# A change to a kernel

A Trainium2 kernel in Tile. Each change is traced through the code before it is run; then its result is given, and at the end why.

## The inputs

From the reference program:

~~~python
D_MODEL = 1024
BATCH = 1
SEQ = 512
DEPTH = 1
EPS = 1e-6
GLA_HEADS = 4
GLA_HDK = 48
GLA_HDV = 96
GLA_DK = GLA_HEADS * GLA_HDK
GLA_DV = GLA_HEADS * GLA_HDV
GLA_LR = 16
GLA_TAU = 16.0
GLA_CHUNK = 64
SB_HEADS = 6
SB_HD = 64
SB_W = SB_HEADS * SB_HD
SB_BLOCK = 128
POOL_WINDOWS = (2, 4, 8, 16)
POOL_GROUPS = 4
POOL_GC = 64
POOL_W = POOL_GROUPS * POOL_GC
POOL_MAX = 16
D_MIX = GLA_DV + SB_W + POOL_W
PROJ_SIZES = (GLA_DK, GLA_DK, GLA_DV, GLA_DV, GLA_LR, SB_W, SB_W, SB_W, POOL_W)
D_PROJ = GLA_DK * 2 + GLA_DV * 2 + GLA_LR + SB_W * 3 + POOL_W
MOE_GROUPS = 4
MOE_EPG = 8
N_EXPERTS = MOE_GROUPS * MOE_EPG
MOE_TOPK = 2
D_EXPERT = 256
PLE_DIM = 256
kernel_name = "hybrid_gla_stickbreak_pool_hmoe"
_drawn_inputs = setup_inputs
def setup_inputs(seed: int = 0) -> dict:
    key = jax.random.key(seed)
    ks = jax.random.split(key, 24)
    L, D = DEPTH, D_MODEL
    nrm = lambda k, shape, s: jax.random.normal(k, shape, jnp.float32) * s
    gain = lambda k, shape: 1.0 + 0.02 * jax.random.normal(k, shape, jnp.float32)
    return {
        "x": nrm(ks[0], (BATCH, SEQ, D), 1.0),
        "p": nrm(ks[1], (DEPTH, BATCH, SEQ, PLE_DIM), 1.0),
        "norm1_g": gain(ks[2], (L, D)),
        "w_in": nrm(ks[3], (L, D, D_PROJ), D ** -0.5),
        "gla_w_lr2": nrm(ks[4], (L, GLA_LR, GLA_DK), GLA_LR ** -0.5),
        "gla_b_lr": nrm(ks[5], (L, GLA_DK), 0.1),
        "gla_norm_g": gain(ks[6], (L, GLA_HDV)),
        "pool_w": nrm(ks[7], (L, POOL_GROUPS, POOL_GC, POOL_GC), POOL_GC ** -0.5),
        "pool_scale": gain(ks[8], (L, POOL_W)),
        "w_out": nrm(ks[9], (L, D_MIX, D), D_MIX ** -0.5),
        "norm2_g": gain(ks[10], (L, D)),
        "router_group_w": nrm(ks[11], (L, D, MOE_GROUPS), D ** -0.5),
        "router_group_b": nrm(ks[12], (L, MOE_GROUPS), 0.01),
        "router_exp_w": nrm(ks[13], (L, D, N_EXPERTS), D ** -0.5),
        "router_exp_b": nrm(ks[14], (L, N_EXPERTS), 0.01),
        "exp_w_gate": nrm(ks[15], (L, N_EXPERTS, D, D_EXPERT), D ** -0.5),
        "exp_w_up": nrm(ks[16], (L, N_EXPERTS, D, D_EXPERT), D ** -0.5),
        "exp_w_down": nrm(ks[17], (L, N_EXPERTS, D_EXPERT, D), D_EXPERT ** -0.5),
        "ple_norm_g": gain(ks[18], (L, D)),
        "ple_gate_w": nrm(ks[19], (L, D, D), D ** -0.5),
        "ple_gate_b": nrm(ks[20], (L, D), 0.01),
        "ple_proj_w": nrm(ks[21], (L, PLE_DIM, D), PLE_DIM ** -0.5),
        "final_norm_g": gain(ks[22], (D,)),
    }
def setup_inputs(seed=0):
    import zlib
    import numpy as np
    out = dict(_drawn_inputs(seed))
    spreads = {}
    factors = {'gla_norm_g': 14.157,
     'pool_scale': 11.63,
     'router_group_b': 8.0,
     'router_exp_b': 18.707,
     'ple_norm_g': 64.0,
     'ple_gate_b': 64.0,
     'final_norm_g': 8.01,
     'norm2_g': 4.388}
    for name, (base, spread) in spreads.items():
        noise = np.random.default_rng([zlib.crc32(name.encode()), seed]).standard_normal(out[name].shape)
        drawn = base * np.exp(spread * noise) if base else spread * noise
        out[name] = __import__('jax').numpy.asarray(drawn.astype(out[name].dtype))
    for name, factor in factors.items():
        out[name] = (out[name] * factor).astype(out[name].dtype)
    return out
~~~

## The kernel

This version passes the check below. Parts that the changes do not touch are left out, as marked.

~~~python
from contextlib import ExitStack, nullcontext
import concourse.bass as bass
import concourse.tile as tile
from concourse import mybir
from concourse._compat import with_exitstack
F32 = mybir.dt.float32
F32R = mybir.dt.float32r
BF = mybir.dt.bfloat16
I32 = mybir.dt.int32
U32 = mybir.dt.uint32
U8 = mybir.dt.uint8
AF = mybir.ActivationFunctionType
ALU = mybir.AluOpType
PSUM = bass.MemoryType.PSUM
P = 128
S = 512
D = 1024
NT = S // P
KC = D // P
EPS = 1e-6
NWP = 5
WO_EARLY = (4, 5, 6, 7)
WO_LATE = (3, 0, 1, 2)
W_IN = (384, 400, 384, 384, 256, 384, 384)
FILL = (8, 3, 0, 1, 0, 1, 0, 1, 0, 1, 1, 1, 4, 2, 2, 2, 9)
PLE = (2, 1, 2, 3, 1, 2)
AHEAD = 3
NR, NL = 4, 9
CLEAR = (7, 8, 9, 10)
CAP = 64
def bcast(ap, parts=P):
    return bass.AP(tensor=ap.tensor, offset=ap.offset, ap=[[0, parts]] + [list(a) for a in ap.ap])
class Banks:
    USES = {"pj": (0, 1, 2), "z": (3, 4, 5, 6), "po": (7,),
            "pe": (0, 1, 2), "gu": (0, 1), "dn": (2, 3), "sc": (4, 5), "s4": (4, 5, 2, 3), "pg": (0, 1, 2, 3),
            "xt": (6,), "ht": (7,)}
    def __init__(self, pool):
        self.pool, self.n = pool, {}
    def __call__(self, name, use):
        i = self.n[use] = self.n.get(use, -1) + 1
        banks = self.USES[use]
        return self.pool.tile([P, 512], F32, name=name, tag=f"b{banks[i % len(banks)]}")
def rsqrt_cols(nc, pool, ms, n, tag, K):
    r = pool.tile([P, n], F32, name=tag, tag=tag, bufs=2)
    nc.gpsimd.tensor_tensor(r, ms, K["mhalf"][:, :n], ALU.pow)
    return r
def split(nc, h, l, src):
    nc.scalar.activation(h, src, AF.Copy)
    nc.vector.tensor_tensor(l, src, h.bitcast(F32), ALU.subtract)
def out_proj(nc, K, mixh, mixl, hf, t, ks):
    p = K["ps"]("po", "pj")
    n = 0
    ts_, hs = slice(t * P, (t + 1) * P), slice(hf * 512, hf * 512 + 512)
    for i, k in enumerate(ks):
        for a, b in ((mixh, 0), (mixh, 1), (mixl, 0)):
            nc.tensor.matmul(p, a[k][:, ts_], K["wo"][k][:, b, hs], start=(n == 0), stop=(n == 3 * len(ks) - 1))
            n += 1
        if i < len(ks) - 1:
            yield
    y = K["h1"][t][:, hs]
    nc.vector.tensor_tensor(y, y, p, ALU.add)
    yield
def mixers(ctx, tc, A, K, dbg):
    nc = tc.nc
    V, SC, PE, G = nc.vector, nc.scalar, nc.tensor, nc.gpsimd
    ident, mix, ps = K["ident"], K["mix"], K["ps"]
    sv = mix.tile([P, NT, 512], F32, name="sv", tag="m0")[:, :, :384]
    chunk = {}
    for i, js in ((3, (2, 3)), (1, (4, 5)), (2, (6, 7))):
        m = mix.tile([P, len(js), 2, S], F32R, name="mx", tag=f"m{i}")
# ... lines 71 to 75 left out
    pp = pctx.enter_context(tc.tile_pool(name="proj", bufs=1, side="left"))
    gectx = ExitStack()
    ge = gectx.enter_context(tc.tile_pool(name="ge", bufs=1, side="right"))
    gqT = ge.tile([P, 2, S], F32, name="gqT")
    gkT = ge.tile([P, 2, S], F32, name="gkT")
    gv = ge.tile([P, NT, 384], F32, name="gv")
    gs = ge.tile([P, NT, 384], F32, name="gs")
    sp = ge.tile([P, NT, 256], F32, name="sp")
    ntri = ge.tile([P, P], F32R, name="ntri")
    nones = ge.tile([P, P], F32R, name="nones")
    cum = ge.tile([P, P], F32R, name="cum")
    mask = ge.tile([P, 64], F32, name="mask")
    wlr2 = ge.tile([P, 256], F32, name="wlr2")
    wpool = ge.tile([P, 2, P], F32, name="wpool")
    pcol = ge.tile([P, 5], F32, name="pcol")
    pcorr = ge.tile([P, 2, 16], F32, name="pcorr")
    gng = ge.tile([P, 384], F32, name="gng")
    sbctx = ExitStack()
    sb = sbctx.enter_context(tc.tile_pool(name="sb", bufs=1, side="right"))
    half = lambda name: sb.tile([P, 16 + S], F32, name=name, tag="half", bufs=4)
    sqk = {}
    skl = K["eu"].tile([P, 3, S], F32R, name="skl", tag="u7")
    en = [0]
    def e_tile():
        n, en[0] = en[0] % 6, en[0] + 1
        return (gs, gv)[n // 3].rearrange("p t n -> p (t n)")[:, 512 * (n % 3):512 * (n % 3) + 512]
    def pj():
        return ps("pj", "pj")
    def pz():
        return ps("z", "z")
    xh = [pp.tile([P, S], F32R, name=f"xh{i}") for i in range(KC)]
    xl = [pp.tile([P, S], F32R, name=f"xl{i}") for i in range(KC)]
    g1 = pp.tile([P, KC], F32, name="g1")
    nc.scalar.dma_start(g1, A["norm1_g"])
    wp = []
    zeros = K["eu"].tile([P, 2048], F32, name="zero", tag="u6")
    G.memset(zeros[:, 256:], 0.0)
    def load_w(upto):
        with tc.high_priority() if len(wp) > 3 else nullcontext():
            while len(wp) < min(upto, 28):
                j, k0 = len(wp) // 4, 2 * (len(wp) % 4)
                raw = pp.tile([P, 2, 400], F32, name="wraw", tag="wraw", bufs=3)[:, :, :W_IN[j]]
                got = nc.sync.dma_start(raw, A["w_in"][j][:, k0:k0 + 2, :W_IN[j]])
                if len(wp) in CLEAR:
                    n = 256 * CLEAR.index(len(wp))
                    with tc.issue_after(got.ins):
                        nc.sync.dma_start(K["yd"][n:n + 256, :].rearrange("(p a) n -> p (a n)", a=2), zeros)
                w = pp.tile([P, 2, 2, 400], F32R, name="wp", tag="wp", bufs=NWP)[:, :, :, :W_IN[j]]
                split(nc, w[:, 0], w[:, 1], raw)
                wp.append(w)
    def piece(j, k):
        load_w(4 * j + k // 2 + NWP)
        w = wp[4 * j + k // 2]
        return w[:, 0, k % 2], w[:, 1, k % 2]
    xr = []
    for k in range(KC):
        tag, n = ("half", 4) if k < 7 else ("a", 2)
        xr.append(e_tile() if k < 3 else sb.tile([P, S], F32, name="xr", tag=tag, bufs=n))
        ld = nc.sync.dma_start(xr[k], A["xT"][k])
        if k % 2 == 0:
            load_w(k // 2 + 1)
        SC.activation(xh[k], xr[k], AF.Copy, scale=g1[:, k:k + 1])
        V.scalar_tensor_tensor(xl[k], xr[k], g1[:, k:k + 1], xh[k].bitcast(F32), ALU.mult, ALU.subtract)
    for k in range(KC):
        SC.activation(xr[k], xr[k], AF.Square)
        if k > 1:
            (G if k % 2 else V).tensor_tensor(xr[k % 2], xr[k % 2], xr[k], ALU.add)
    V.tensor_tensor(xr[0], xr[0], xr[1], ALU.add)
    with tc.issue_after(ld.ins):
        nc.sync.dma_start(ident, A["ident"])
        tri = sb.tile([P, 1280], F32, name="tri", tag="tl", bufs=2)[:, :256]
# ... lines 147 to 153 left out
    onec = pp.tile([P, 1], F32, name="onec")
    V.memset(onec, 1.0)
    ms = pp.tile([P, NT], F32, name="ms")
    rs = pp.tile([P, NT], F32, name="rs")
    R = pp.tile([P, S], F32, name="R")
    def warm(n):
        V.memset(zeros[:, :256], 0.0)
        z = zeros.bitcast(BF)[:, :512]
        p = pj()
        for _ in range(n):
            PE.matmul(p, z[:, :P], z, start=True, stop=True)
    def rms_cols():
        pm = ps("pm", "po")
        for t in range(NT):
            PE.matmul(pm[:, t:t + 1], xr[0][:, t * P:(t + 1) * P], onec, start=True, stop=True)
        V.tensor_scalar(ms, pm[:, :NT], 1.0 / D, EPS, ALU.mult, ALU.add)
        G.tensor_tensor(rs, ms, K["mhalf"][:, :NT], ALU.pow)
    def rms_row():
        pr = ps("pr", "po")
        for t in range(NT):
            PE.transpose(pr[:, t * P:(t + 1) * P], rs[:, t:t + 1].to_broadcast([P, P]), ident)
        SC.activation(R, pr, AF.Copy)
    def proj_T(j, blocks, at={}):
        p = [pj() for _ in blocks]
# ... lines 178 to 185 left out
        def rest():
            for (_, out, scale), q in zip(blocks, p):
                if isinstance(out, list):
                    for i, o in enumerate(out):
                        V.tensor_tensor(o, q[64 * i:64 * i + 64], R[64 * i:64 * i + 64], ALU.mult)
                elif scale is None:
                    V.tensor_tensor(out, q, R, ALU.mult)
                else:
                    V.scalar_tensor_tensor(out, q, scale, R, ALU.mult, ALU.mult)
        return rest
    def proj_tok(j, out, at={}, lr=None):
        p = [pz() if j == 1 else pj() for _ in range(3)] + [ps("po", "po") if j == 6 else pz()]
        n = 0
        for k in range(KC):
# ... lines 200 to 205 left out
        for t in range(NT):
            SC.activation(out[:, t, :], p[t][:, :384], AF.Copy, scale=rs[:, t:t + 1])
            if lr is not None:
                SC.activation(lr[:, t, :16], p[t][:, 384:400], AF.Copy, scale=rs[:, t:t + 1])
    off = {2: 0, 3: 256, 1: 384, 0: 768}
    def sb_head(h, out):
# ... lines 212 to 214 left out
        th = sb.tile([P, 1280], F32R, name="th", tag="th", bufs=2)
        tl = sb.tile([P, 1280], F32R, name="tl", tag="tl", bufs=2)
        a = out[i0] = sb.tile([P, 1280], F32, name="a", tag="a", bufs=2)
        below = None
        def parts(o, n, t):
            V.tensor_copy(th[:, o:o + n], t[:, :n])
            V.tensor_tensor(tl[:, o:o + n], t[:, :n], th[:, o:o + n].bitcast(F32), ALU.subtract)
        for blocks in ((2, 3), (1,), (0,)):
            z = ps("z", "z")
            base = off[blocks[0]]
            n = sum(S - b * P for b in blocks)
            for i, b in enumerate(blocks):
                o = off[b] - base
# ... lines 228 to 236 left out
            SC.activation(e[:, :n], z[:, :n], AF.Abs)
            SC.activation(e[:, :n], e[:, :n], AF.Exp, scale=-1.0)
            SC.activation(e[:, :n], e[:, :n], AF.Ln, bias=1.0)
            V.scalar_tensor_tensor(tt[:, :n], z[:, :n], 0.0, e[:, :n], ALU.max, ALU.add)
# ... lines 241 to 276 left out
    def pool_mix(c, u):
        w = [sb.tile([P, 1280], F32, name="pw", tag=("a", "tl")[c], bufs=2)[:, :16 + S] for _ in range(2)]
        cur = u
        steps = (1, 2) if c == 0 else (1, 2, 4, 8)
# ... lines 281 to 293 left out
        SC.activation(y, p, AF.Copy, scale=pcol[:, 2 + c:3 + c])
        split(nc, mixh[6 + c], mixl[6 + c], y)
    def log_sigmoid(out, x, tmp):
        SC.activation(tmp, x, AF.Abs)
        SC.activation(tmp, tmp, AF.Exp, scale=-1.0)
        SC.activation(tmp, tmp, AF.Ln, bias=1.0)
        V.scalar_tensor_tensor(out, x, 0.0, tmp, ALU.min, ALU.subtract)
    def gate_decay():
        for t in range(NT):
            p = pz()[:, :256]
            r = slice(32 * t, 32 * t + 32)
            PE.matmul(p, lrT[r], wlr2[r], start=True, stop=True)
            log_sigmoid(sp[:, t], p, e_tile()[:, :256])
    def gate_silu(t):
        tmp, sig = (gl.tile([P, 384], F32, name=n, tag=n, bufs=2) for n in ("tmp", "sig"))
        log_sigmoid(sig, gs[:, t, :], tmp)
        SC.activation(sig, sig, AF.Exp)
        G.tensor_tensor(gs[:, t, :], gs[:, t, :], gng, ALU.mult)
        G.tensor_tensor(gs[:, t, :], gs[:, t, :], sig, ALU.mult)
    def qk(j, *which, at={}):
        src = [half("sq")[:, :S] for _ in which]
        out = proj_T(j, [(i, x, 0.125 if kind == "q" else None) for x, (i, kind, c) in zip(src, which)], at)
        def rest():
            out()
            for x, (i, kind, c) in zip(src, which):
                if c not in sqk:
                    sqk[c] = K["eu"].tile([P, 4, S], F32R, name="sqk", tag=f"u{4 + c}")
# ... lines 321 to 365 left out
    for k in WO_EARLY:
        w = K["wo"][k] = K["eu"].tile([P, 2, D], F32R, name="wo", tag=f"u{k}")
        for hf in range(2):
            raw = pp.tile([P, 2, 400], F32, name="wraw", tag="wraw", bufs=3).rearrange("p k n -> p (k n)")[:, :512]
# ... lines 370 to 374 left out
    hp = ctx.enter_context(tc.tile_pool(name="hp", bufs=1, side="left"))
    h1 = K["h1"] = [hp.tile([P, D], F32, name=f"h1_{t}") for t in range(NT)]
# ... lines 377 to 379 left out
    def fill(n):
        for _ in range(n):
            next(parts, None)
    gctx = ExitStack()
    gl = gctx.enter_context(tc.tile_pool(name="gl", bufs=1, side="right"))
    E1 = gl.tile([P, 2, S], F32, name="E1")
    spl, sph = (gl.tile([P, NT, 256], F32R, name="sp2", tag=tag) for tag in ("E2", "E3"))
    kot = sp
    spf = sp.rearrange("p t n -> p (t n)")
    att = [gl.tile([P, NT, 64], F32, name=f"att{h}") for h in range(4)]
    ST = mix.tile([P, 2, 7, 96], F32, name="ST", tag="m0")
    o = gv
    oms = gl.tile([P, NT, 4], F32, name="oms")
# ... lines 393 to 395 left out
    for t in range(NT):
        SC.activation(sph[:, t], sp[:, t], AF.Copy)
        V.tensor_tensor(spl[:, t], sp[:, t], sph[:, t].bitcast(F32), ALU.subtract)
    chunks = lambda a: a.rearrange("p (n s) -> p n s", s=64)
    hv = lambda a: a.rearrange("p (h v) -> p h v", h=4)
    pe = ExitStack()
    pe.enter_context(tc.manual_schedule(engines={mybir.EngineType.PE}))
    cums = []
    for c in range(2):
        p = pz()
        for t in range(NT):
            for x in (sph, spl):
                PE.matmul(p[:, t * P:(t + 1) * P], x[:, t, c * P:(c + 1) * P], cum, start=(x is sph), stop=(x is spl))
        cums.append(p)
    E2, E3 = (gl.tile([P, 2, S], F32, name=tag, tag=tag) for tag in ("E2", "E3"))
    for c, p in enumerate(cums):
        SC.activation(E2[:, c, :], p, AF.Exp, scale=-1.0)
        SC.activation(E1[:, c, :], p, AF.Exp)
    for c in range(2):
        V.tensor_tensor(E2[:, c, :], E2[:, c, :], gkT[:, c, :], ALU.mult)
# ... lines 416 to 428 left out
    for t in range(NT):
        p = pz()
        for c in range(2):
            PE.transpose(p[:, c * P:(c + 1) * P], E3[:, c, t * P:(t + 1) * P], ident)
        SC.activation(kot[:, t, :], p[:, :256], AF.Copy)
    fill(FILL[1])
    gq2 = [gqT, E3]
    G.memset(E3[:64], 0.0)
    SC.activation(E3[64:], gqT[64:], AF.Copy)
    G.memset(gqT[64:], 0.0)
    for t in range(NT):
        gate_silu(t)
    for n in range(7):
# ... lines 442 to 447 left out
        for c in range(2):
            if n == 0:
                V.tensor_copy(ST[:, c, 0], p[:, c, :96])
            else:
                V.scalar_tensor_tensor(ST[:, c, n], ST[:, c, n - 1], E1[:, c, n * 64 + 63:n * 64 + 64], p[:, c, :96],
                                       ALU.mult, ALU.add)
        fill(FILL[2 + n])
    def heads(t):
# ... lines 456 to 461 left out
        for h in range(4):
            for par in range(2):
# ... lines 464 to 466 left out
                PE.matmul(p[64 * par:64 * par + 64, 96 * h:96 * h + 96], gq2[i][:, c, n * 64:n * 64 + 64], ST[:, c, n - 1],
                          start=False, stop=False, skip_group_check=True)
        SC.activation(o[:, t, :], p[:, :384], AF.Copy)
        for h in range(4):
            SC.activation(spf[:, (h % 2) * 96:(h % 2) * 96 + 96], p[:, 96 * h:96 * h + 96], AF.Square, accum_out=oms[:, t, h:h + 1])
        V.tensor_scalar(oms[:, t], oms[:, t], 1.0 / 96, EPS, ALU.mult, ALU.add)
        ors = rsqrt_cols(nc, gl, oms[:, t], 4, "ors", K)
        V.tensor_tensor(hv(o[:, t]), hv(o[:, t]), ors[:, :, None].to_broadcast([P, 4, 96]), ALU.mult)
        V.tensor_tensor(o[:, t], gs[:, t], o[:, t], ALU.mult)
    def finish(t):
        p = ps("pt", "z")
        for c in range(3):
            PE.transpose(p[:, c * P:(c + 1) * P], o[:, t, c * P:(c + 1) * P], ident)
        pv = p[:, :384].rearrange("p (c n) -> p c n", c=3)
        ts_ = slice(t * P, (t + 1) * P)
        SC.activation(m[:, :, 0, ts_], pv[:, :2], AF.Copy)
        SC.activation(mixh[2][:, ts_], pv[:, 2], AF.Copy)
        V.tensor_tensor(m[:, :, 1, ts_], pv[:, :2], m[:, :, 0, ts_].bitcast(F32), ALU.subtract)
        V.tensor_tensor(mixl[2][:, ts_], pv[:, 2], mixh[2][:, ts_].bitcast(F32), ALU.subtract)
# ... lines 486 to 488 left out
    m = mix.tile([P, 2, 2, S], F32R, name="mx", tag="m0")
    for j in range(2):
        mixh[j], mixl[j] = m[:, j, 0], m[:, j, 1]
    for t in range(NT):
        finish(t)
        fill(FILL[13 + t])
    pe.close()
    if dbg:
        for i in range(8):
# ... lines 498 to 502 left out
def body(tc, A, out, dbg=None, stage=9):
    nc = tc.nc
    G = nc.gpsimd
    with ExitStack() as ctx:
        K = {}
        per = ctx.enter_context(tc.tile_pool(name="per", bufs=1, side="left"))
        K["mix"] = ctx.enter_context(tc.tile_pool(name="mix", bufs=1, side="right"))
        K["ident"] = per.tile([P, P], F32, name="ident")
        K["mhalf"] = per.tile([P, 16], F32, name="mhalf")
        G.memset(K["mhalf"], -0.5)
        K["eu"] = ctx.enter_context(tc.tile_pool(name="eu", bufs=1, side="left"))
        K["ps"] = Banks(ctx.enter_context(tc.tile_pool(name="ps", bufs=1, space=PSUM)))
        nc.scalar.preload_act_table_set("natural_log_exp_and_others")
        K["dram"] = ctx.enter_context(tc.tile_pool(name="dram", bufs=1, space=bass.MemoryType.DRAM))
        K["yd"] = K["dram"].tile([2 * S, D], F32, name="yd")
# ... lines 518 to 520 left out
def ffn(ctx, tc, A, K, mixh, mixl, out, dbg, stage):
    nc = tc.nc
    V, SC, PE, G = nc.vector, nc.scalar, nc.tensor, nc.gpsimd
    AX = mybir.AxisListType.X
    ident, mix = K["ident"], K["mix"]
    dram, yd = K["dram"], K["yd"]
    ul = ctx.enter_context(tc.tile_pool(name="ul", bufs=1, side="left"))
    cw = ctx.enter_context(tc.tile_pool(name="cw", bufs=1, side="left"))
    mw = ctx.enter_context(tc.tile_pool(name="mw", bufs=1, side="left"))
    ur = ctx.enter_context(tc.tile_pool(name="ur", bufs=1, side="right"))
    h1 = K["h1"]
    ring = [(ul, f"u{i}") for i in range(3, NL)] + [(K["eu"], f"u{k}") for k in WO_EARLY]
    ring += [(ul, "u2")] + [(ur, f"u{i}") for i in range(NR)]
    raw_slots = ring[NL - 4], (ul, "u2")
    wo_slots = [(ul, "u0"), (ul, "u1"), (mix, "m1"), (mix, "m2")]
    ring += wo_slots[:2]
    slot_of = {}
    def unit(dt, shape, slot=None):
        slot = slot or ring.pop(0)
        u = slot[0].tile(shape, dt, name="unit", tag=slot[1])
        slot_of[id(u)] = slot, u
        return u
    def free(*us):
        ring.extend(slot_of[id(u)][0] for u in us)
    def big(n, dt=F32, shape=(P, D)):
        return mw.tile(list(shape), dt, name="big", tag=f"big{n}")
    def xt_half(hf, dt=F32):
        return mw.tile([P, 4, P], dt, name="xT", tag=f"xT{hf}")
    order = ExitStack()
    order.enter_context(tc.manual_schedule(engines={mybir.EngineType.SP}))
    g2c = cw.tile([P, KC], F32, name="g2c")
    rw = cw.tile([P, KC, 36], F32, name="rw", tag="rw")
    rb = mw.tile([P, 36], F32, name="rb")
    cm = cw.tile([P, 3, P], BF, name="cm")
    io = cw.tile([P, 104], F32, name="io")
    g3c = cw.tile([P, KC], F32, name="g3c")
    stri, ones, identb = cm[:, 0], cm[:, 1], cm[:, 2]
    iota32, iota64 = io[:, 0:32], io[:, 32:96]
    cmf = cw.tile([P, 448], F32, name="cmf", tag="cmf")[:, :384]
    ps = K["ps"]
    wo = K["wo"]
    def load_wo():
        raws = [unit(F32, [P, 2, D], slot) for slot in raw_slots]
        for i, k in enumerate(WO_LATE):
            raw = raws[i // 2][:, i % 2]
            nc.sync.dma_start(raw, A["w_out"][k])
            wo[k] = unit(F32R, [P, 2, D], wo_slots[i])
            SC.activation(wo[k][:, 0], raw, AF.Copy)
            (V if i >= 2 else G).tensor_tensor(wo[k][:, 1], raw, wo[k][:, 0].bitcast(F32), ALU.subtract)
    def part(hf, t, ks):
        for _ in out_proj(nc, K, mixh, mixl, hf, t, ks):
            pass
    slab, loads = {}, []
    def load_units(m=96):
        while ring and m and len(slab) < 96:
            n, m = len(slab), m - 1
            n = n - n % 6 + (0, 3, 1, 4, 2, 5)[n % 6]
            slab[n] = unit(F32, [P, 2048])
            loads.append(nc.sync.dma_start(slab[n], A["w_exp"][n // 3, n % 3]).ins)
            if len(loads) > AHEAD:
                tc.add_manual_dep(loads[-1], loads[-1 - AHEAD].name,
                                  mybir.DependencyInfo(mybir.DependencyClass.Sync, mybir.DependencyReason.DATA))
# ... lines 583 to 591 left out
    load_units(2)
    pT = big(0)
    nc.sync.dma_start(pT, A["pT"])
    pW = unit(F32, [P, 2, D])
    nc.sync.dma_start(pW, A["ple_proj_w"])
    eo = [mix.tile([P, 2, D], F32, name="eo", tag=m) for m in ("m2", "m1")]
    def ple_steps():
        for j in range(8):
            t, hf = j // 2, j % 2
            p = ps("pe", "pe")
            for k in range(2):
                PE.matmul(p, pT[:, k * S + t * P:k * S + (t + 1) * P], pW[:, k, hf * 512:hf * 512 + 512], start=(k == 0), stop=(k == 1))
                if k:
                    e = SC.activation(eo[t // 2][:, t % 2, hf * 512:hf * 512 + 512], p, AF.Copy)
                yield e if k else None
    ple_left = ple_steps()
    def ple(n):
        return [next(ple_left) for _ in range(n)][-1]
    V.tensor_copy(cm.rearrange("p a b -> p (a b)"), cmf)
    V.tensor_tensor(rw, rw, g2c[:, :, None].to_broadcast([P, KC, 36]), ALU.mult)
    tnd = dram.tile([S, D], F32, name="tnd")
    Ab = mw.tile([P, NT, 32], BF, name="Ab")
    pr_ = cw.tile([P, 448], F32, name="pr", tag="cmf")
# ... lines 615 to 617 left out
    gp = mw.tile([P, NT, 8], F32, name="gp")
    V.memset(gp, -3.0e38)
    def small(name, n, dt=F32, bufs=2):
        return mw.tile([P, n], dt, name=name, tag=name, bufs=bufs)
    def zt(name):
        return ps(name, "z")
    rt_in = {}
    xg = []
    def route_in(t, hf):
        if hf == 0:
            rt_in[t] = small("ms2", 2), {}, ps("pl", "po")
        ms2, hT, pl = rt_in[t]
        hs = slice(hf * 512, hf * 512 + 512)
        p = zt("xt")
        for k in range(4):
            PE.transpose(p[:, k * P:(k + 1) * P], h1[t][:, (4 * hf + k) * P:(4 * hf + k + 1) * P], ident)
        hT[hf] = xt_half(hf)
        SC.activation(hT[hf].rearrange("p k n -> p (k n)"), p, AF.Copy)
        junk = mw.tile([P, 512], BF, name="junk", tag="hidT")
        SC.activation(junk, h1[t][:, hs], AF.Square, accum_out=ms2[:, hf:hf + 1])
    def logits(t, hf):
        ms2, hT, pl = rt_in[t]
        for k in range(4 * hf, 4 * hf + 4):
            PE.matmul(pl[:, :36], hT[hf][:, k % 4], rw[:, k], start=(k == 0), stop=(k == KC - 1))
    def route(t):
        (ms2, hT, pl), ms = rt_in[t], small("ms", 1)
        V.tensor_tensor(ms, ms2[:, 0:1], ms2[:, 1:2], ALU.add)
        V.tensor_scalar(ms, ms, 1.0 / D, EPS, ALU.mult, ALU.add)
        r = rsqrt_cols(nc, mw, ms, 1, "rs2", K)
        tn = xg[1] if t == NT - 1 else big(1)
        SC.activation(tn, h1[t], AF.Copy, scale=r)
        nc.sync.dma_start(tnd[t * P:(t + 1) * P, :], tn)
        yield
        lg = small("lg", 32)
        V.scalar_tensor_tensor(gp[:, t, :4], pl[:, :4], r, rb[:, :4], ALU.mult, ALU.add)
        V.scalar_tensor_tensor(lg, pl[:, 4:36], r, rb[:, 4:], ALU.mult, ALU.add)
        yield
        g8, gi = small("g8", 8, bufs=3), small("gi", 8, U32)
        V.max(g8, gp[:, t])
        yield
        V.max_index(gi, g8, gp[:, t])
        yield
        gf, oh = small("gf", 1), small("oh4", 4)
        V.tensor_copy(gf, gi[:, 0:1])
        yield
        V.tensor_scalar(oh, iota32[:, :4], gf, None, ALU.is_equal)
        V.tensor_scalar(gf, gf, 8.0, None, ALU.mult)
        yield
        pr, ein = small("pr", 32), small("ein", 8)
        V.tensor_tensor(pr.rearrange("p (g e) -> p g e", g=4), lg.rearrange("p (g e) -> p g e", g=4),
                        oh[:, :, None].to_broadcast([P, 4, 8]), ALU.mult)
        yield
        V.tensor_reduce(ein, pr.rearrange("p (g e) -> p e g", g=4), AX, ALU.add)
        yield
        e8, ei = small("e8", 8, bufs=3), small("ei", 8, U32)
        V.max(e8, ein)
        yield
        V.max_index(ei, e8, ein)
        yield
        id2 = small("id2", 2, bufs=3)
        V.tensor_scalar(id2, ei[:, 0:2], gf, None, ALU.add)
        yield
        c0 = small("c0", 32, bufs=3)
        V.tensor_scalar(c0, iota32, id2[:, 0:1], None, ALU.is_equal)
        yield
        V.scalar_tensor_tensor(Ab[:, t], iota32, id2[:, 1:2], c0, ALU.is_equal, ALU.add)
        chosen[t] = g8, e8, id2, c0
    def position(t):
        pp = zt("pp")
        for j in range(t):
            PE.matmul(pp[:, :32], ones, Ab[:, j], start=(j == 0), stop=False)
        PE.matmul(pp[:, :32], stri, Ab[:, t], start=(t == 0), stop=True)
        V.scalar_tensor_tensor(posA[:, t], Ab[:, t], -1024.0, pp[:, :32], ALU.mult, ALU.add)
    def weights(t, g8, e8, id2, c0):
        few = small("few", 8, bufs=3)
        ngm, d, ed, gsum = (few[:, i:i + 1] for i in range(4))
        ge = few[:, 4:]
        V.tensor_scalar(ngm, g8[:, 0:1], -1.0, None, ALU.mult)
        V.tensor_tensor(d, e8[:, 1:2], e8[:, 0:1], ALU.subtract)
        SC.activation(ge, gp[:, t, :4], AF.Exp, bias=ngm, accum_out=gsum)
        SC.activation(ed, d, AF.Exp)
        yield
        wk, den = small("wk", 2), small("den", 1)
        V.scalar_tensor_tensor(den, ed, 1.0, gsum, ALU.add, ALU.mult)
        V.reciprocal(wk[:, 0:1], den)
        V.tensor_tensor(wk[:, 1:2], ed, wk[:, 0:1], ALU.mult)
        V.tensor_scalar(Rt[:, t, :, 8:10], iota32.rearrange("p (i e) -> p i e", e=2), id2[:, 1:2], float(S), ALU.is_equal, ALU.mult)
        c1 = cw = small("c1", 32)
        V.tensor_scalar(c1, iota32, id2[:, 1:2], wk[:, 1:2], ALU.is_equal, ALU.mult)
        V.scalar_tensor_tensor(cw, c0, wk[:, 0:1], c1, ALU.mult, ALU.add)
        rt = lambda i: Rt[:, t, :, 2 * i:2 * i + 2]
        pe = lambda a: a.rearrange("p (i e) -> p i e", e=2)
        V.tensor_copy(rt(0), pe(cw))
        V.tensor_tensor(pe(c0), pe(cw), rt(0), ALU.subtract)
        V.tensor_copy(rt(1), pe(c0))
        V.tensor_tensor(rt(2), pe(c0), rt(1), ALU.subtract)
    chosen = {}
    halves = [(t, hf) for t in range(NT) for hf in range(2)]
    def run(steps, n=99):
        for _ in range(n):
            if next(steps, 0) == 0:
                return False
        return True
    with tc.manual_schedule(engines={mybir.EngineType.PE}):
        for hf in range(2):
            part(hf, 0, WO_LATE[:2])
        for n in range(len(halves)):
            part(halves[n][1], halves[n][0], WO_LATE[2:] if n < 2 else WO_LATE)
            if n >= 3:
                logits(*halves[n - 3])
            if n >= 1:
                route_in(*halves[n - 1])
            if n >= 3:
                t, hf = halves[n - 3]
                if hf:
                    run(route(t))
                    load_units((2, 2, 0)[t])
                    if t > 0:
                        position(t - 1)
                        run(weights(t - 1, *chosen[t - 1]))
        ring.append((mix, "m3"))
        logits(*halves[-3])
        route_in(*halves[-1])
    if dbg:
        for t in range(NT):
            dbg(f"h1{t}", h1[t])
        dbg("posA", posA.rearrange("p t e -> p (t e)"))
    if stage < 2:
        return
    Dm = {}
    SL = mw.tile([P, 4, 10], F32, name="SL")
    wsl = mw.tile([P, 16], F32, name="wsl")
    idx = mw.tile([P, 16], I32, name="idx")
    idy = mw.tile([P, 16], I32, name="idy")
    xg2 = mix.tile([P, 2, D], F32, name="xg", tag="m0")
# ... lines 753 to 755 left out
    def slot_sums(i, c0, c1):
        p = ps("sl", "ht")
        for t in range(NT):
            PE.matmul(p[:, c0:c1], Dm[i][:, t].rearrange("p e s -> p (e s)"), Rt[:, t, i, c0:c1], start=(t == 0), stop=(t == NT - 1))
        V.tensor_copy(SL[:, i % 4, c0:c1], p[:, c0:c1])
    def one_hot(i, t):
        if t == 0:
            Dm[i] = mw.tile([P, NT, 2, 64], BF, name="Dm", tag="Dm")
        V.tensor_tensor(Dm[i][:, t], iota64[:, None, :].to_broadcast([P, 2, 64]),
                        posA[:, t, 2 * i:2 * i + 2, None].to_broadcast([P, 2, 64]), ALU.is_equal)
    def fetch(i):
        slot_sums(i, 6 if i < 2 else 0, 8 if i < 2 else 10)
        V.scalar_tensor_tensor(idx[:, i:i + 1], SL[:, i % 4, 6:7], 1024.0, SL[:, i % 4, 7:8], ALU.add, ALU.add)
        G.indirect_dma_start(out=xg[i % 2], out_offset=None, in_=tnd,
                             in_offset=bass.IndirectOffsetOnAxis(ap=idx[:, i:i + 1], axis=0),
                             bounds_check=S - 1, oob_is_err=False)
    def slots_of(i):
        for t in range(NT):
            one_hot(i, t)
        fetch(i)
    def slot_weights(i):
        if i < 2:
            slot_sums(i, 0, 10)
        no = small("no", 1)
        V.tensor_tensor(no, SL[:, i % 4, 6:7], SL[:, i % 4, 7:8], ALU.add)
        for e in range(2):
            r = slice(64 * e, 64 * e + 64)
            V.tensor_reduce(wsl[r, i:i + 1], SL[r, i % 4, :6].rearrange("p (c e) -> p e c", e=2)[:, e], AX, ALU.add)
            V.scalar_tensor_tensor(idy[r, i:i + 1], SL[r, i % 4, 8 + e:9 + e], 1024.0, no[r], ALU.add, ALU.add)
    def gather_T(i, hf):
        xTs[i, hf] = xt_half(hf)
        p = ps("xt", "dn" if hf else "xt")
        for k in range(4):
            PE.transpose(p[:, k * P:(k + 1) * P], xg[i % 2][:, (4 * hf + k) * P:(4 * hf + k + 1) * P], ident)
        V.tensor_tensor(xTs[i, hf], p.rearrange("p (a b) -> p a b", a=4),
                        g2c[:, 4 * hf:4 * hf + 4, None].to_broadcast([P, 4, P]), ALU.mult)
    hid_, out_, DTs = {}, {}, {}
    def gate_up(i, between):
        w = [[slab[6 * i + 3 * e + j] for j in range(3)] for e in range(2)]
        gu = ps("gu", "gu")
        for k in range(KC):
            for e in range(2):
                PE.matmul(gu[64 * e:64 * e + 64], xTs[i, k // 4][:, k % 4, 64 * e:64 * e + 64], w[e][k // 4][:, 512 * (k % 4):512 * (k % 4) + 512],
                          start=(k == 0), stop=(k == KC - 1))
            if k < KC - 1:
                between(k)
        sg, hid = mw.tile([P, 256], F32, name="sg", tag="hidT"), cw.tile([P, 256], F32, name="hid", tag="rw")
        SC.activation(sg, gu[:, :256], AF.Silu)
        V.scalar_tensor_tensor(hid, sg, wsl[:, i:i + 1], gu[:, 256:], ALU.mult, ALU.mult)
        hid_[i] = w, hid
        between(KC - 1)
    def onehot_T(i):
        pD = ps("pD", "xt").bitcast(BF)[:, :512].rearrange("p (t n) -> p t n", t=NT)
        for t in range(NT):
            PE.transpose(pD[:, t], Dm[i][:, t].rearrange("p e s -> p (e s)"), identb)
        DTs[i] = xt_half(0, F32R)
        SC.activation(DTs[i], pD, AF.Copy)
    def down(i, behind=lambda n: None):
        w, hid = hid_[i]
        pT = ps("ht", "ht")[:, :256].rearrange("p (f n) -> p f n", f=2)
        hT = mw.tile([P, 2, P], F32, name="hidT", tag="hidT")
        for f in range(2):
            PE.transpose(pT[:, f], hid[:, f * P:(f + 1) * P], ident)
        SC.activation(hT, pT, AF.Copy)
        behind(0)
        o = out_[i] = []
        if i < 15:
            o = big(i % 2)
        for hf in range(2):
            dn = ps("dn", "dn")
            for f in range(2):
                for e in range(2):
                    PE.matmul(dn[64 * e:64 * e + 64], hT[:, f, 64 * e:64 * e + 64],
                              w[e][2][:, 1024 * f + 512 * hf:1024 * f + 512 * hf + 512],
                              start=(f == 0), stop=(f == 1))
            if i < 15:
                SC.activation(o[:, 512 * hf:512 * hf + 512], dn, AF.Copy)
                continue
            o2 = big(hf, F32R, (P, 2, 512))
            oh, ol = o2[:, 0], o2[:, 1]
            SC.activation(oh, dn, AF.Copy)
            V.tensor_tensor(ol, dn, oh.bitcast(F32), ALU.subtract)
            o.append((oh, ol))
            behind(1 + hf)
        if i < 15:
            G.indirect_dma_start(out=yd, out_offset=bass.IndirectOffsetOnAxis(ap=idy[:, i:i + 1], axis=0), in_=o, in_offset=None,
                                 bounds_check=2 * S - 1, oob_is_err=False)
    def scatter(j):
        t, hf = j // 2, j % 2
        sc = ps("sc", "sc")
        for q in range(2):
            PE.matmul(sc, DTs[15][:, t], out_[15][hf][q], start=(q == 0), stop=(q == 1))
        y = h1[t][:, 512 * hf:512 * hf + 512]
        V.tensor_tensor(y, y, sc, ALU.add)
    gr, gw = [], {}
    def gate_load(j):
        gr.append(unit(F32, [P, 2, D]))
        nc.sync.dma_start(gr[j], A["ple_gate_w"][:, 2 * j:2 * j + 2])
    def gate_hi(k):
        w = gw[k] = unit(F32R, [P, 2, D])
        SC.activation(w[:, 0], gr[k // 2][:, k % 2], AF.Copy, scale=g3c[:, k:k + 1])
    def gate_lo(k):
        V.scalar_tensor_tensor(gw[k][:, 1], gr[k // 2][:, k % 2], g3c[:, k:k + 1], gw[k][:, 0].bitcast(F32), ALU.mult, ALU.subtract)
    order.enter_context(tc.manual_schedule(engines={mybir.EngineType.PE}))
    with tc.manual_schedule(engines={mybir.EngineType.DVE}):
        position(1)
        steps = [route(t) for t in (NT - 2, NT - 1)]
        run(steps[0], 7)
        ple(PLE[0])
        logits(NT - 1, 0)
        ple(PLE[1])
        logits(NT - 1, 1)
        for t in (0, 1):
            one_hot(0, t)
        load_units(1)
        while run(steps[0], 1):
            run(steps[1], 1)
        ple(PLE[2])
        position(NT - 2)
        run(steps[1])
        load_units(1)
        ple(PLE[3])
        one_hot(0, 2)
        position(NT - 1)
        ple(PLE[4])
        one_hot(0, 3)
        fetch(0)
        G.memset(xg[1], 0.0)
        for t in range(NT):
            one_hot(1, t)
        ple(PLE[5])
        fetch(1)
        steps = [weights(t, *chosen[t]) for t in (1, 2, 3)]
        for w in steps:
            run(w, 1)
        for w in steps:
            run(w)
    ple(15 - sum(PLE))
    for hf in range(2):
        gather_T(0, hf)
    done = ple(1)
    with tc.issue_after(done.ins):
        SC.preload_act_table_set("silu_and_others")
    free(pW)
    hold = dram.tile([1, 1], I32, name="hold")
    nc.sync.dma_start(hold, idx[:1, 1:2])
    load_units()
    def between(i):
        def go(k):
            if k == (0 if i else 3) and i + 2 < 16:
                slots_of(i + 2)
            if k == 4 and i < 2:
                for t in range(NT):
                    one_hot(i, t)
            if k == (2 if i > 1 else 6):
                slot_weights(i)
            if k == 5 and i + 1 < 16:
                gather_T(i + 1, 0)
            if i == 15 and k == 5:
                onehot_T(i)
        return go
    ys = []
    def add_y(t):
        for r in range(2):
            V.tensor_tensor(h1[t], h1[t], ys[t][:, r], ALU.add)
    def load_y(t):
        ys.append(unit(F32, [P, 2, D]))
        nc.sync.dma_start(ys[t], yd.rearrange("(r n) d -> n r d", r=2)[t * P:(t + 1) * P])
    ends = ExitStack()
    for i in range(16):
        if i == 14:
            ends.enter_context(tc.manual_schedule(engines={mybir.EngineType.Activation, mybir.EngineType.DVE}))
        gate_up(i, between(i))
        free(*(slab[6 * i + n] for n in (0, 3, 1, 4)))
        if i == 15:
            break
        load_units()
        gather_T(i + 1, 1)
        down(i)
        free(slab[6 * i + 2], slab[6 * i + 5])
        load_units()
        if i == 14:
            gate_load(0)
            load_y(0)
            for j in range(1, 4):
                gate_load(j)
            rows = mix.tile([P, 2, D], F32, name="rows", tag="m0")
            nc.sync.dma_start(rows[:, 0], bcast(A["ple_gate_b"]))
            for t in range(1, NT):
                load_y(t)
            nc.sync.dma_start(rows[:, 1], bcast(A["final_norm_g"]))
    free(slab[92], slab[95])
    def mean_sq(ms, m):
        if ms is None:
            ms = small("ms", 1)
            V.tensor_scalar(ms, m, 1.0 / D, EPS, ALU.mult, ALU.add)
        else:
            V.scalar_tensor_tensor(ms, m, 1.0 / D, ms, ALU.mult, ALU.add)
        return ms
    hT, rh = {}, {}
    def turn(t, hf):
        if hf == 0:
            hT[t] = unit(F32R, [P, 2, D], slot_of[id(ys[t])][0])
        p = ps("xt", "xt" if hf else "ht")
        for k in range(4):
            PE.transpose(p[:, k * P:(k + 1) * P], h1[t][:, (4 * hf + k) * P:(4 * hf + k + 1) * P], ident)
        hs = slice(hf * 512, hf * 512 + 512)
        SC.activation(hT[t][:, 0, hs], p, AF.Copy)
        return lambda: V.tensor_tensor(hT[t][:, 1, hs], p, hT[t][:, 0, hs].bitcast(F32), ALU.subtract)
    def rms(t):
        m2 = small("pm", 2)
        for hf in range(2):
            SC.activation(junk[:, hf], h1[t][:, hf * 512:hf * 512 + 512], AF.Square, accum_out=m2[:, hf:hf + 1])
        ms = mean_sq(mean_sq(None, m2[:, 0:1]), m2[:, 1:2])
        rh[t] = rsqrt_cols(nc, mw, ms, 1, "rsp", K)
    def prep(t):
        for hf in range(2):
            turn(t, hf)()
        rms(t)
    def gate(t, p, k, hs, ab, start, stop):
        ks = slice(k * P, k * P + P)
        for n, (a, b) in enumerate(ab):
            PE.matmul(p, hT[t][:, a, ks], gw[k][:, b, hs], start=start and n == 0, stop=stop and n == len(ab) - 1)
    def finish(t, pieces, first=lambda j, p, hs: None):
        m, ms, ot = small("lm", 4), None, unit(F32, [P, D], ov_slots[t % 2])
        h3 = [h3s[:, 2 * (t % 2) + hf] for hf in range(2)]
        for j, (hf, c, n, p) in enumerate(pieces):
            hs = slice(hf * 512 + c, hf * 512 + c + n)
            first(j, p, hs)
            g = h3[hf][:, c:c + n]
            V.scalar_tensor_tensor(g, p, rh[t], rows[:, 0, hs], ALU.mult, ALU.add)
            SC.activation(g, g, AF.Sigmoid)
            V.tensor_tensor(g, g, eo[t // 2][:, t % 2, hs], ALU.mult)
            V.tensor_tensor(g, g, h1[t][:, hs], ALU.add)
            SC.activation(junk[:, hf, c:c + n], g, AF.Square, accum_out=m[:, j:j + 1])
            V.tensor_tensor(ot[:, hs], g, rows[:, 1, hs], ALU.mult)
            ms = mean_sq(ms, m[:, j:j + 1])
        r = rsqrt_cols(nc, mw, ms, 1, "rsl", K)
        SC.activation(ot[:, :512], ot[:, :512], AF.Copy, scale=r)
        nc.scalar.dma_start(out[t * P:(t + 1) * P, :512], ot[:, :512])
        V.tensor_scalar(ot[:, 512:], ot[:, 512:], r, None, ALU.mult)
        nc.sync.dma_start(out[t * P:(t + 1) * P, 512:], ot[:, 512:])
    def last(t, at={}):
        def products(j, p, hs):
            for k in range(KC):
                at.get((j, k), int)()
                gate(t, p, k, hs, ((0, 0), (0, 1), (1, 0)), k == 0, k == KC - 1)
        pieces = [(0, 0, 512), (1, 0, 512)] if t < NT - 1 else [(0, 0, 512), (1, 0, 256), (1, 256, 256)]
        finish(t, [(hf, c, n, ps("pg", "pg")[:, :n]) for hf, c, n in pieces], products)
    def tail(sums=lambda t: None):
        for t in range(NT):
            at = {}
            if t + 1 < NT:
                at[0, 6 if t == 0 else 2], at[1, 1] = lambda: sums(t + 1), lambda: prep(t + 1)
            last(t, at)
    def sums(t):
        add_y(t)
        for hf in range(2):
            scatter(2 * t + hf)
    def split_gate(k):
        gate_hi(k)
        gate_lo(k)
        if k % 2:
            free(gr[k // 2])
    def behind_down(n):
        if n == 0:
            add_y(0)
        if n == 1:
            split_gate(0)
    down(15, behind_down)
    for hf in range(2):
        scatter(hf)
    split_gate(1)
    lo = [turn(0, hf) for hf in range(2)]
    for f in lo:
        f()
    for k in range(2, KC):
        split_gate(k)
    ov_slots = ring[:4]
    junk, h3s = (unit(F32, shape, slot) for shape, slot in zip(([P, 2, 512], [P, 4, 512]), ring[4:]))
    SC.preload_act_table_set("sigmoid_and_others")
    rms(0)
    tail(sums)
    ends.close()
    order.close()
    cws = mw.tile([P, NT, 32], F32, name="cws", tag="Dm")
# ... lines 1042 to 1045 left out
    om, on = mw.tile([P, 1], BF, name="om"), mw.tile([1, 1], I32, name="on")
# ... lines 1047 to 1053 left out
    def overflow():
        ocd = dram.tile([32, P, NT], F32, name="ocd")
        for t in range(NT):
            nc.sync.dma_start(ocd.rearrange("e p t -> p e t")[:, :, t], cws[:, t])
        with tc.For_i(0, 32, 1) as e:
            w = [unit(F32, [P, 2048], ov_slots[j]) for j in range(3)]
            for j in range(3):
                nc.sync.dma_start(w[j], A["w_exp"][bass.ds(e, 1), j].rearrange("o p n -> (o p) n"))
            oc = mw.tile([P, NT], F32, name="oc")
            nc.sync.dma_start(oc, ocd[bass.ds(e, 1)].rearrange("o p n -> (o p) n"))
            for t in range(NT):
# ... lines 1065 to 1076 left out
                sg, hid = mw.tile([P, 256], F32, name="sg", tag="hidT"), cw.tile([P, 256], F32, name="hid", tag="rw")
# ... lines 1078 to 1080 left out
                hT = mw.tile([P, 2, P], F32, name="hidT", tag="hidT")
                for f in range(2):
                    PE.transpose(pT[:, f], hid[:, f * P:(f + 1) * P], ident)
                SC.activation(hT, pT, AF.Copy)
                for hf in range(2):
                    dn = ps("dn", "dn")
                    for f in range(2):
                        PE.matmul(dn, hT[:, f], w[2][:, 1024 * f + 512 * hf:1024 * f + 512 * hf + 512],
                                  start=(f == 0), stop=(f == 1))
                    y = h1[t][:, 512 * hf:512 * hf + 512]
                    V.tensor_tensor(y, y, dn, ALU.add)
    with tc.If(n_over > 0):
        overflow()
        prep(0)
        tail()
def pack(inp):
# ... lines 1097 to 1108 left out
    for s in sizes:
        parts.append(w[:, off:off + s])
        off += s
    gq, gk, gvw, gow, glr, sq, sk, svw, pu = parts
    def pad48(a):
        return np.pad(a.reshape(-1, 4, 48), ((0, 0), (0, 0), (0, 16))).reshape(-1, 256)
# ... lines 1115 to 1138 left out
    d["gla_g"] = np.tile(g["gla_norm_g"].reshape(-1), 4)
    i = np.arange(P)
    same = (i[:, None] // 64) == (i[None, :] // 64)
# ... lines 1142 to 1173 left out
_NAMES = ("x", "p", "norm1_g", "w_in", "gla_w_lr2", "gla_b_lr", "gla_norm_g", "pool_w", "pool_scale", "w_out",
          "norm2_g", "router_group_w", "router_group_b", "router_exp_w", "router_exp_b", "exp_w_gate", "exp_w_up",
          "exp_w_down", "ple_norm_g", "ple_gate_w", "ple_gate_b", "ple_proj_w", "final_norm_g")
def kernel(**inputs):
# ... lines 1178 to 1183 left out
    for n, a in packed.items():
        a = np.ascontiguousarray(a)
        arrays[f"in_{n}_dram"] = a
        A[n] = nc.dram_tensor(f"in_{n}_dram", a.shape, mybir.dt.from_np(a.dtype), kind="ExternalInput").ap()
    out = nc.dram_tensor("out_0_dram", (S, D), F32, kind="ExternalOutput").ap()
    with tile.TileContext(nc, schedule_with_timeline_sim=True) as tc:
        body(tc, A, out)
    r = run_bass_kernel_spmd(nc, [arrays], core_ids=[0])
    return r.results[0]["out_0_dram"].reshape(1, S, D)
~~~

## The check

Each version is built for the chip and then run in the instruction-level simulator with its race detector on. The run must end, and the outputs must be finite and agree with the reference within bounds. A version can fail by a data race, a semaphore race, a deadlock, NaN or inf, wrong values, a read of memory that it has not written, or a refusal by the build. The simulator fills memory that was never written with NaN and refuses most reads of bytes that still belong to an earlier tile. Tile gives a tile its slot at its first write; tiles of one tag take their slots in the order in which the code first writes them, while other ready work may be reordered; a deadlock over slots is found when the kernel is built.

## Change 1, to the kernel above

~~~diff
--- before.py
+++ after.py
@@ -23,7 +23,6 @@
 WO_LATE = (3, 0, 1, 2)
 W_IN = (384, 400, 384, 384, 256, 384, 384)
 FILL = (8, 3, 0, 1, 0, 1, 0, 1, 0, 1, 1, 1, 4, 2, 2, 2, 9)
-PLE = (2, 1, 2, 3, 1, 2)
 AHEAD = 3
 NR, NL = 4, 9
 CLEAR = (7, 8, 9, 10)
@@ -632,9 +631,10 @@
         for k in range(4):
             PE.transpose(p[:, k * P:(k + 1) * P], h1[t][:, (4 * hf + k) * P:(4 * hf + k + 1) * P], ident)
         hT[hf] = xt_half(hf)
-        SC.activation(hT[hf].rearrange("p k n -> p (k n)"), p, AF.Copy)
+        turned = SC.activation(hT[hf].rearrange("p k n -> p (k n)"), p, AF.Copy)
         junk = mw.tile([P, 512], BF, name="junk", tag="hidT")
-        SC.activation(junk, h1[t][:, hs], AF.Square, accum_out=ms2[:, hf:hf + 1])
+        with tc.issue_after(turned.ins):
+            SC.activation(junk, h1[t][:, hs], AF.Square, accum_out=ms2[:, hf:hf + 1])
     def logits(t, hf):
         ms2, hT, pl = rt_in[t]
         for k in range(4 * hf, 4 * hf + 4):
@@ -695,7 +695,7 @@
         V.tensor_scalar(ngm, g8[:, 0:1], -1.0, None, ALU.mult)
         V.tensor_tensor(d, e8[:, 1:2], e8[:, 0:1], ALU.subtract)
         SC.activation(ge, gp[:, t, :4], AF.Exp, bias=ngm, accum_out=gsum)
-        SC.activation(ed, d, AF.Exp)
+        K["exp"] = SC.activation(ed, d, AF.Exp)
         yield
         wk, den = small("wk", 2), small("den", 1)
         V.scalar_tensor_tensor(den, ed, 1.0, gsum, ALU.add, ALU.mult)
@@ -860,48 +860,47 @@
     with tc.manual_schedule(engines={mybir.EngineType.DVE}):
         position(1)
         steps = [route(t) for t in (NT - 2, NT - 1)]
-        run(steps[0], 7)
-        ple(PLE[0])
         logits(NT - 1, 0)
-        ple(PLE[1])
+        ple(1)
         logits(NT - 1, 1)
+        run(steps[0], 9)
+        run(steps[1], 1)
+        run(steps[0])
         for t in (0, 1):
             one_hot(0, t)
         load_units(1)
-        while run(steps[0], 1):
-            run(steps[1], 1)
-        ple(PLE[2])
+        ple(1)
         position(NT - 2)
         run(steps[1])
         load_units(1)
-        ple(PLE[3])
+        ple(2)
         one_hot(0, 2)
         position(NT - 1)
-        ple(PLE[4])
+        ple(1)
         one_hot(0, 3)
         fetch(0)
         G.memset(xg[1], 0.0)
         for t in range(NT):
             one_hot(1, t)
-        ple(PLE[5])
+        ple(2)
         fetch(1)
         steps = [weights(t, *chosen[t]) for t in (1, 2, 3)]
         for w in steps:
             run(w, 1)
         for w in steps:
             run(w)
-    ple(15 - sum(PLE))
+    with tc.issue_after(K["exp"].ins):
+        SC.preload_act_table_set("silu_and_others")
+    ple(2)
     for hf in range(2):
         gather_T(0, hf)
-    done = ple(1)
-    with tc.issue_after(done.ins):
-        SC.preload_act_table_set("silu_and_others")
-    free(pW)
     hold = dram.tile([1, 1], I32, name="hold")
     nc.sync.dma_start(hold, idx[:1, 1:2])
     load_units()
     def between(i):
         def go(k):
+            if i == 0 and k < 7:
+                ple(1)
             if k == (0 if i else 3) and i + 2 < 16:
                 slots_of(i + 2)
             if k == 4 and i < 2:
@@ -914,19 +913,18 @@
             if i == 15 and k == 5:
                 onehot_T(i)
         return go
-    ys = []
-    def add_y(t):
+    def add_y():
         for r in range(2):
-            V.tensor_tensor(h1[t], h1[t], ys[t][:, r], ALU.add)
-    def load_y(t):
-        ys.append(unit(F32, [P, 2, D]))
-        nc.sync.dma_start(ys[t], yd.rearrange("(r n) d -> n r d", r=2)[t * P:(t + 1) * P])
+            for t in range(NT):
+                G.dma_start(h1[t], yd[r * S + t * P:r * S + (t + 1) * P], accum_op=ALU.add)
     ends = ExitStack()
     for i in range(16):
         if i == 14:
             ends.enter_context(tc.manual_schedule(engines={mybir.EngineType.Activation, mybir.EngineType.DVE}))
         gate_up(i, between(i))
         free(*(slab[6 * i + n] for n in (0, 3, 1, 4)))
+        if i == 0:
+            free(pW)
         if i == 15:
             break
         load_units()
@@ -935,14 +933,11 @@
         free(slab[6 * i + 2], slab[6 * i + 5])
         load_units()
         if i == 14:
-            gate_load(0)
-            load_y(0)
-            for j in range(1, 4):
+            add_y()
+            for j in range(4):
                 gate_load(j)
             rows = mix.tile([P, 2, D], F32, name="rows", tag="m0")
             nc.sync.dma_start(rows[:, 0], bcast(A["ple_gate_b"]))
-            for t in range(1, NT):
-                load_y(t)
             nc.sync.dma_start(rows[:, 1], bcast(A["final_norm_g"]))
     free(slab[92], slab[95])
     def mean_sq(ms, m):
@@ -955,7 +950,7 @@
     hT, rh = {}, {}
     def turn(t, hf):
         if hf == 0:
-            hT[t] = unit(F32R, [P, 2, D], slot_of[id(ys[t])][0])
+            hT[t] = unit(F32R, [P, 2, D], hT_slots[t])
         p = ps("xt", "xt" if hf else "ht")
         for k in range(4):
             PE.transpose(p[:, k * P:(k + 1) * P], h1[t][:, (4 * hf + k) * P:(4 * hf + k + 1) * P], ident)
@@ -1009,7 +1004,6 @@
                 at[0, 6 if t == 0 else 2], at[1, 1] = lambda: sums(t + 1), lambda: prep(t + 1)
             last(t, at)
     def sums(t):
-        add_y(t)
         for hf in range(2):
             scatter(2 * t + hf)
     def split_gate(k):
@@ -1018,14 +1012,13 @@
         if k % 2:
             free(gr[k // 2])
     def behind_down(n):
-        if n == 0:
-            add_y(0)
-        if n == 1:
-            split_gate(0)
+        if n < 2:
+            split_gate(n)
     down(15, behind_down)
     for hf in range(2):
         scatter(hf)
-    split_gate(1)
+    hT_slots = ring[6:10]
+    del ring[6:10]
     lo = [turn(0, hf) for hf in range(2)]
     for f in lo:
         f()
~~~

### Trace

1. Hunks, in order.
- The constant `PLE` is deleted.
- `route_in`: the Square into `junk` (tag "hidT") is issued behind the Copy `turned`.
- `weights`: the second Exp is kept as `K["exp"]`.
- DVE block: route(2) is run later than `logits(NT - 1, ...)`; the `ple` counts become 1, 1, 2, 1, 2. With the trailing `ple(2)` they replace the old counts.
- The silu table preload moves before that `ple(2)`; `free(pW)` moves behind `gate_up(0)`.
- `between`: `if i == 0 and k < 7: ple(1)`. This touches PSUM tags of use "pe" while a "gu" tile is open.
- `add_y`: DVE adds and `ys` units become accumulating DMAs from `yd` into `h1`.
- `turn` takes `hT_slots[t]`, cut from `ring[6:10]`; `split_gate(1)` moves into `behind_down`.

2. Name `PLE`. Its uses were `ple(PLE[0..5])` and `15 - sum(PLE)`; all of them are replaced in the hunk. The total must be 16 steps, since `ple_steps` yields twice for each of 8 values of j. In the DVE block: 1 + 1 + 2 + 1 + 2 = 7. The outer `ple(2)` gives 9. `between` at i = 0, k = 0..6 gives 7, together 16. The generator is never advanced past its last yield. Closed.

3. `issue_after(turned.ins)` for the Square. Both are ACT instructions. The Copy needs only the transposes and the slot of `xT{hf}`; the Square needs `h1[t]` and the slot "hidT". The xT slot is released by `logits` of the tile before it, which precedes these transposes in PE order: at trip n, `logits(*halves[n - 3])` comes before `route_in(*halves[n - 1])`, and halves[n - 3] has the same `hf`. No cycle arises here.

4. `logits(NT - 1, 0)` before route(2) reads its logits. Both `pl` tiles come from use "po", which is bank 7 only. Question: can PE wait on a DVE read that waits on PE? The write of pl(3) needs `V.scalar_tensor_tensor(gp[:, t, :4], pl[:, :4], ...)` and its neighbour for t = 2. In the DVE order these follow `position(1)`, whose matmuls are earlier in PE order, and they need pl(2), written by `logits(*halves[-3])`, also earlier. Nothing in front of them on DVE needs `logits(3, .)`. `ple(1)` in between needs bank 0 and `pT`, `pW`. The wait is satisfied, at the cost of time only.

5. Interleaving of route(2) and route(3): tiles carried in `chosen` (g8, e8, id2, c0) have three buffers for t = 1, 2, 3. route(0)'s set is used by `weights(0)` already. route(3)'s first part uses `ms` (2 buffers) and `xg[1]`. The order is consistent on DVE. Closed.

6. Banks of the projection steps. `Banks.__call__` keeps one counter per use, and "pe" is `(0, 1, 2)`. Tile j therefore has tag b(j % 3), with `bufs=1` from the pool. Step s = 2j + k:
- s = 0..8 are done before `gate_up(0)`: j = 0..3 whole, and j = 4, k = 0 (bank 1).
- between(0): s = 9, j = 4, k = 1, bank 1, then its Copy.
- between(1), between(2): j = 5, bank 2.
- between(3): s = 12, j = 6, k = 0, first write of a new tile in bank 6 % 3 = 0.
- between(4): j = 6, k = 1. between(5), between(6): j = 7, bank 1.

7. Bank 2 at j = 5: `gather_T(0, 1)` took use "dn" count 0, bank 2. Its DVE multiply reads the bank and needs nothing from later PE work, so the j = 5 write can proceed.

8. Bank 0 at j = 6. `gu = ps("gu", "gu")` in `gate_up(0)` is the first printed use of "gu", count 0, `USES["gu"][0]` = 0, so tag b0. Its first write is the matmul at k = 0, before between(0). Its accesses go on: matmuls k = 1..7, then `SC.activation(sg, gu[:, :256], AF.Silu)` and the multiply by `gu[:, 256:]`. Its slot is not released before all of these.

9. Can the j = 6 tile get another slot? The tag b0 has one buffer, and tiles of one tag take it in the order of first write: j = 3 (s = 6), then gu(0), then j = 6. The j = 6 matmul waits for gu(0)'s release. That release needs gate/up matmuls of k = 4..7.

10. Can PE run those matmuls first? `order.enter_context(tc.manual_schedule(engines={mybir.EngineType.PE}))` is entered before this code and closed by `order.close()` after `tail(sums)`. The inner `with` closes only DVE. PE keeps the code's order: matmuls k = 3, then ple j = 6, then k = 4. The ple matmul waits for instructions queued behind it on the same engine. The Trainium skill's TensorE page says matmuls start and complete in program order and only weight loads are pulled ahead, so the hardware gives no way out either. The cycle is closed.

11. Could the earlier version show that this overlap is harmless? There `ple(15 - sum(PLE))` and `done = ple(1)` finish all 16 steps before `gate_up(0)`; bank 0 never held both. Left-out lines of `ffn` (753 to 755 and others) could shift a counter only by an extra "pe" or "gu" tile. On the printed lines the counts stand.

12. Table preload: it is behind `K["exp"]`, the last-traced Exp, for t = 3. The ple steps after it use Copy, which the Trainium skill's ScalarE page places in every set. No fault is shown.

13. `add_y` by DMA: issued from GpSimd, which that skill's DMA page requires for accumulation; both sides are F32, source DRAM, destination SBUF. Two accumulates hit each `h1[t]`, and the page demands a completion wait between them. Both are accesses to the tracked tile `h1[t]`, and Tile orders them as write after write. `down(14)`'s scatter to `yd` is traced earlier, and pair 15 does not use `yd`. Closed.

14. Ring count: 17 slots plus "m3" make 18. Four `gr` leave 14, two `gw` leave 12, `free(gr[0])` makes 13. `ring[6:10]` leaves 9. k = 2..7 takes 6 and frees 3, leaving 6: four `ov_slots` and two for `junk`, `h3s`. Exact. `free(pW)` after `gate_up(0)` follows the last traced use of `pW`.

15. Weighing: the only fault is the j = 6 projection tile asking for bank 0 while `gu` of pair 0 is half accumulated in it, on an engine held to program order. It does not depend on timing. Forecast: a deadlock over the slot b0, reported when the kernel is built.

Verdict before the run: it deadlocks (chance of passing: 4 in 100).

### Result

The version deadlocked.

~~~text
DeadlockException: Deadlock detected!
Tile Dm_2626 (needed by I-2627, InstTensorTensor from kernel.py::764) is waiting for a slot of tag 'Dm' (without tag= or offset=, a tile's tag is its name) of pool 'mw' (bufs=1); all of that tag's slots are held by Dm_2607.
Tile pe_2605 (needed by I-2606, InstMatmult from kernel.py::602) is waiting for a slot of tag 'b0' of pool 'ps' (bufs=1); all of that tag's slots are held by gu_2590.
Tile unit_2668 (needed by I-2669, InstDMACopy from kernel.py::578) is waiting for a slot of tag 'u5' of pool 'ul' (bufs=1); all of that tag's slots are held by unit_2011.
If the tiles on a line above must be live at the same time, raise bufs= for their tag or give some of them another tag.
  line 1182, in kernel: with tile.TileContext(nc, schedule_with_timeline_sim=True) as tc:
~~~

## Trying a fix

Steps 8 to 10 already found this fault: pe_2605 is the j = 6 tile of step 6, gu_2590 is pair 0's `gu` in b0, and PE keeps program order. Dm_2626 waits for Dm_2607, whose `slot_sums(2, ...)` matmuls are queued behind I-2606; the load for unit_2668 likewise looks a consequence. The projection tiles need banks that skip b0.

~~~diff
--- before.py
+++ after.py
@@ -32,5 +32,5 @@
 class Banks:
     USES = {"pj": (0, 1, 2), "z": (3, 4, 5, 6), "po": (7,),
-            "pe": (0, 1, 2), "gu": (0, 1), "dn": (2, 3), "sc": (4, 5), "s4": (4, 5, 2, 3), "pg": (0, 1, 2, 3),
+            "pe": (1, 2), "gu": (0, 1), "dn": (2, 3), "sc": (4, 5), "s4": (4, 5, 2, 3), "pg": (0, 1, 2, 3),
             "xt": (6,), "ht": (7,)}
     def __init__(self, pool):
~~~

Even j now take b1 and odd j b2. The j = 4 tile, open across `gather_T(0, 1)` in b2, stays in b1; j = 5 and 7 follow that gather, and j = 6 ends before `gu` of pair 1 takes b1. Each reuse waits only for an ACT copy or DVE multiply of earlier PE work. The rotation is one bank shorter, and the accumulating DMAs and later `ring` slots are still untested; their counts close, so passing is likely. Chance of passing: 85 in 100.

The patched version passed the check.

The pass confirms that keeping the projection tiles out of b0 removes the deadlock; the patched version was not run on a chip. It cures the fault and keeps the overlap of `ple` with `gate_up(0)`, giving up one bank of the "pe" rotation. The forecast's "waits only for an ACT copy or DVE multiply" is too narrow: the first tiles in b1 and b2 follow `out_proj`'s DVE add. Finishing j = 6 and 7 before `gate_up(0)` would lose overlap.

## Why change 1 failed

A PSUM tile whose tag has one buffer cannot be opened between the matmuls of an accumulation that holds that buffer, when the accumulation's remaining matmuls are ordered behind it on the same engine. Both halves are in the code: `ps` has `bufs=1`, and `order` holds a `manual_schedule` on PE. Before the change all 16 `ple` steps ended ahead of `gate_up(0)`.

On a chip. The build stops while the instructions are being ordered, so no program exists and nothing reaches a chip.

The trace in hindsight. The forecast was right; steps 6, 8, 9 and 10 hold and decide the case. The trace did not foresee the blocked `Dm` tile, which follows from the same stall, nor the blocked `u5` tile, which likely does too. The patched version keeps `logits(NT - 1, ...)` ahead of route(2)'s reads (step 4), the accumulating DMAs (step 13) and the `ring[6:10]` slots (step 14), and it passed, which settles those doubts for the check. Step 11 rested partly on left-out lines, and the message bears its counts out.

To carry over. When work with rotating single-buffer PSUM tags is moved between the matmuls of an open accumulation, and PE is held to code order, list the bank of each moved tile by its counter and compare it with the banks still open at that point.
